# A change to a kernel

A Trainium2 kernel in raw Bass for eight cores. Each change is traced through the code before it is run; then its result is given, and at the end why.

## The inputs

From the reference program:

~~~python
D_MODEL = 1024
BATCH = 8
SEQ = 2048
DEPTH = 1
DEC_BATCH = 128
DEC_SEQ = 8
MIX_WIDTH = D_MODEL
GLA_WIDTH = MIX_WIDTH // 2
CONV_CH = MIX_WIDTH - GLA_WIDTH
GLA_HEADS = 4
GLA_DV = GLA_WIDTH // GLA_HEADS
GLA_DK = GLA_DV // 2
GLA_KW = GLA_HEADS * GLA_DK
GATE_RANK = 16
GATE_NORM = 16.0
GLA_CHUNK = 16
CONV_K = 3
D_FF = 4 * D_MODEL
N_MOD = 6
EPS = 1e-6
IN_SIZES = (GLA_KW, GLA_KW, GLA_WIDTH, GATE_RANK, GLA_WIDTH, CONV_CH, CONV_CH, CONV_CH)
D_IN_PROJ = 2 * GLA_KW + 2 * GLA_WIDTH + GATE_RANK + 3 * CONV_CH
def setup_inputs(seed: int = 0) -> dict:
    key = jax.random.key(seed)
    ks = jax.random.split(key, 24)
    nrm = lambda k, s, sc: jax.random.normal(k, s, jnp.float32) * sc
    return {
        "x_prompt": nrm(ks[0], (BATCH, SEQ, D_MODEL), 1.0),
        "x_sample": nrm(ks[1], (DEC_BATCH, DEC_SEQ, D_MODEL), 1.0),
        "state_gla": nrm(ks[2], (DEPTH, DEC_BATCH, GLA_HEADS, GLA_DK, GLA_DV), 0.3),
        "state_conv": nrm(ks[3], (DEPTH, DEC_BATCH, CONV_K - 1, CONV_CH), 1.0),
        "c_prompt": nrm(ks[4], (BATCH, D_MODEL), 1.0),
        "c_sample": nrm(ks[5], (DEC_BATCH, D_MODEL), 1.0),
        "w_ada": nrm(ks[6], (DEPTH, D_MODEL, N_MOD * D_MODEL), 0.5 * D_MODEL ** -0.5),
        "b_ada": nrm(ks[7], (DEPTH, N_MOD * D_MODEL), 0.02),
        "norm1_g": 1.0 + nrm(ks[8], (DEPTH, D_MODEL), 0.02),
        "w_in": nrm(ks[9], (DEPTH, D_MODEL, D_IN_PROJ), D_MODEL ** -0.5),
        "w_gate_up": nrm(ks[10], (DEPTH, GATE_RANK, GLA_KW), GATE_RANK ** -0.5),
        "b_gate": nrm(ks[11], (DEPTH, GLA_KW), 0.02),
        "gla_norm_g": 1.0 + nrm(ks[12], (DEPTH, GLA_WIDTH), 0.02),
        "w_conv": nrm(ks[13], (DEPTH, CONV_K, CONV_CH), CONV_K ** -0.5),
        "w_out": nrm(ks[14], (DEPTH, MIX_WIDTH, D_MODEL), MIX_WIDTH ** -0.5),
        "norm2_g": 1.0 + nrm(ks[15], (DEPTH, D_MODEL), 0.02),
        "w_up": nrm(ks[16], (DEPTH, D_MODEL, D_FF), D_MODEL ** -0.5),
        "w_down": nrm(ks[17], (DEPTH, D_FF, D_MODEL), D_FF ** -0.5),
        "final_g": 1.0 + nrm(ks[18], (D_MODEL,), 0.02),
    }
~~~

## The kernel

This version passes the check below. Parts that the changes do not touch are left out, as marked.

~~~python
from contextlib import ExitStack
import numpy as np
import ml_dtypes
import concourse.bass as bass
import concourse.mybir as mybir
from concourse.bass_utils import run_bass_kernel_spmd
F32 = mybir.dt.float32
BF16 = mybir.dt.bfloat16
AF = mybir.ActivationFunctionType
ALU = mybir.AluOpType
EPS = 1e-6
NCORES = 8
D = 1024
DIN = 3088
DFF = 4096
NE = 8
ESZ = DFF // NE
NT = 17
LAST = NT - 1
NX = 5
NB = 4
SPOS = 9
LAG = 3
NBLK = 9
NU = NBLK * NE
DT = NT + 4
VECS = (1, 0, 2, 4, 3, 5)
VEC_SLOT = {0: 0, 1: 1, 3: 2, 4: 3}
ADA_SLOT = (0, 1, 2, 0, 1, 2, 1, 2, 0, 1, 2, 0)
ADA_USE = [ADA_SLOT[:j + 1].count(ADA_SLOT[j]) for j in range(12)]
MOD_AT = {6: 6, 7: 7, 8: 9, 9: 8, 10: 10, 12: 11}
def V(apobj, dims):
    return bass.AP(apobj.tensor, apobj.offset, [list(apobj.ap[0])] + [list(d) for d in dims])
C_BG, C_WC, C_NG, C_GG, C_BA, C_EP, C_ES, C_SMT = 0, 2, 14, 30, 34, 82, 210, 338
NCF = 354
CB_ID, CB_MP, CB_MS, CB_SP, CB_SS = 0, 128, 256, 384, 640
NCB = 896
# ... lines 38 to 50 left out
    cb[:, CB_MS:CB_MS + 128] = (s <= t) & (s // 8 == t // 8)
    cb[:, CB_SP:CB_SP + 256] = (np.arange(256)[None, :] % 128 != 0)
    cb[:, CB_SS:CB_SS + 256] = (np.arange(256)[None, :] % 8 != 0)
    return cf, cb.astype(ml_dtypes.bfloat16)
def row_of(i):
    return i if i < SPOS else i - 1
def block_tiles(b):
    return [j for j in (2 * b, 2 * b + 1) if j < NT]
SEL_IN = {5: (10, 0), 6: (10, 1), 7: (11, 0), 8: (11, 1)}
def evac_after(u):
    d = u - LAG
    return d // NE if d >= 0 and d % NE == NE - 1 else None
def norms_in(u):
    b, e = u // NE, u % NE
    first, second = (2, 6) if b else (6, 7)
    if e in (first, second) and b + 1 < NBLK:
        j = 2 * (b + 1) + (e == second)
        if j < NT:
            return [NT + j]
    return []
def x_slot(n):
    return n if n < 7 else (n - 7) % NX
def x_use(n):
    return len([m for m in range(n + 1) if x_slot(m) == x_slot(n)])
def late_outs(k):
    return {5: (0, 1, None), 6: (2, 3, 4)}.get(k, (k - 2 if k > 6 else None, None, None))
def pe_order():
    yield "bT", 0
    yield "bT", 1
    yield "mod", 0
    yield "bT", 2
    yield "bT", 3
    yield "mod", 1
    yield "vpart", 0
    yield "mod", 2
    yield "vpart", 1
    yield "mod", 3
    yield "vpart", 2
    yield "vpart", 3
    yield "bgu", 0
    yield "bgu", 1
    for m in range(4):
        yield "bqk", m
    yield "r", 0
    yield "r", 1
    yield "att", 0
    yield "r", 2
    yield "r", 3
    yield "bH", 0
    yield "o", 0
    yield "kv", 0
    for c in (1, 2, 3):
        yield "bH", c
    yield "att", 1
    yield "oT", 0
    yield "T", 4
    yield "bC", 0
    yield "o", 1
    yield "kv", 1
    for c in (1, 2, 3):
        yield "bC", c
    yield "att", 2
    yield "oT", 1
    for k in range(NB, NT):
        head, mid, end = late_outs(k)
        yield "gz", k
        yield "H", k
        if head is not None:
            yield "out", head
        if k > NB:
            yield "att", k - 1
            yield "C", k
        yield "gu", k
        yield "v", k
        if k == NB:
            yield "o", 2
            yield "kv", 2
            yield "mod", 4
            yield "bB", 0
            yield "bB", 1
            yield "mod", 5
            yield "bB", 2
            yield "att", 3
# ... lines 134 to 155 left out
        if k in MOD_AT:
            yield "mod", MOD_AT[k]
        if k == NB:
            yield "B", k
# ... lines 160 to 180 left out
    yield "oT", LAST
    yield "up", 4
    yield "out", LAST
    yield "down", 0
    yield "down", 1
    for u in range(5, NU + LAG):
        if u < NU:
            yield "up", u
            for n in norms_in(u):
                if n < DT:
                    yield "T", n
        if u in SEL_IN:
            yield "sel", SEL_IN[u]
        yield "down", u - LAG
def vparts(q):
    return {0: [(-1, (0,)), (0, (0,)), (1, (0,)), (2, (0,))],
            1: [(-1, (1,)), (0, (1,)), (1, (1,)), (2, (1,)), (3, (0, 1))]}.get(q, [(j, (q,)) for j in range(-1, NB)])
def block_size(u):
    return 128 * len(block_tiles(u // NE))
def fills_of(u):
    return 4 * block_size(u) // 512
BANK = {"gz": 0, "gu": 0, "mod": 0, "v": 1, "oT": 1, "C": 2, "r": 3,
        "att": 4, "o": 4, "qk": 5, "kT": 5, "kv": 5, "B": 6, "T": 7, "H": 7}
UPS = (0, 1, 6, 7)
FIRST = (2, 3, 6, 7, 0)
def bank_uses():
    used, fills = {}, [0] * 8
    ring = [0]
    ring_first = [0]
    def use(key, bank):
        fills[bank] += 1
        used[key] = (bank, fills[bank])
    def next_up():
        ring[0] += 1
        return UPS[(ring[0] - 1) % 4]
    for what, i in pe_order():
        if what == "vpart":
            for j, quarters in vparts(i):
                if 0 in quarters:
                    use(("bgz", 0) if j < 0 else ("v", j), (2, 3, 1, 4, 5)[j + 1])
        elif what == "bgu":
            use((what, i), 6 + i)
        elif what in ("bqk", "bH", "bC", "bB") or (what == "r" and i < NB) or (what == "mod" and i in (4, 5)):
            use((what, i), FIRST[ring_first[0] % 5])
            ring_first[0] += 1
        elif what == "mod" and i < 4:
            use(("mod", i), 0)
        elif what == "bT":
            if i == NB - 1:
                for q in range(4):
                    use(("bT", q), 4 + q)
        elif what == "T":
            bank = 7 if i != NT else 2
            if i > NT + 1:
                bank = next_up()
            use(("T", i), bank)
        elif what == "sel":
            use(("sel", i), next_up() if i[0] >= 10 else {(4, 1): 3, (5, 1): 6}.get(i, 0))
        elif what == "out":
            use(("out", i, 0), 3 if i in (1, 3) else 2)
            use(("out", i, 1), 2 if i in (1, 3) else 3)
        elif what == "att":
            use(("kT", i), 5)
            use(("att", i), 4)
        elif what == "kvs":
            use((what, i), 0 if i == 6 else (5, 1)[i % 2])
        elif what == "up":
            for f in range(fills_of(i)):
                use(("up", i, f), next_up())
        elif what == "down":
            if i % NE == 0:
                for t in range(len(block_tiles(i // NE))):
                    for half in range(2):
# ... lines 254 to 257 left out
def build_program():
    nc = bass.Bass("TRN2", target_bir_lowering=False)
    def din(name, shape, dt=F32):
        return nc.dram_tensor(name, list(shape), dt, kind="ExternalInput").ap()
    def dout(name, shape):
        return nc.dram_tensor(name, list(shape), F32, kind="ExternalOutput").ap()
# ... lines 264 to 285 left out
    x1d = nc.dram_tensor("x1_spill", [NT * 128, D], F32, kind="Internal").ap()
    U = bank_uses()
    with ExitStack() as es:
        E = es.enter_context
        def sb(name, shape, dt=F32):
            return E(nc.sbuf_tensor(name, list(shape), dt))
        def sem(name):
            return E(nc.semaphore(name))
        wmix = sb("wmix", [128, 4224 + 5 * 4096 + 8192], BF16)
        wpre = sb("wpre", [128, 6 * 4096], BF16)
        late = sb("late", [128, 4096])
        w_vg = wmix[:, 0:4224].rearrange("p (k n) -> p k n", k=8)
        mix_chunk = [wmix[:, 4224 + 4096 * i:4224 + 4096 * (i + 1)] for i in range(7)]
        w_H, w_C, w_r, w_B, w_qk = [mix_chunk[i].rearrange("p (k n) -> p k n", k=8) for i in range(5)]
# ... lines 300 to 318 left out
        G = [sb("G_p", [128, D]), sb("G_s", [128, D])]
# ... lines 320 to 367 left out
        ss4 = sb("ss4", [128, 12])
        epsb = sb("epsb", [128, 1])
        eps_ap = epsb[:, 0:1]
        def flat(t):
            return t[:, :, :].rearrange("p a b -> p (a b)")
        aT = [flat(hT[0]), flat(hT[1]), flat(za).bitcast(BF16), flat(zb).bitcast(BF16), flat(hin).bitcast(BF16)]
        pb = [E(nc.psum_tensor(f"pb{i}", [128, 512], F32)) for i in range(8)]
        pbb = [p[:, :].bitcast(BF16) for p in pb]
        ident_b = cst_b[:, CB_ID:CB_ID + 128]
        in_cst, in_cst2, in_cT, in_brow, in_us = sem("in_cst"), sem("in_cst2"), sem("in_cT"), sem("in_b_row"), sem("in_u_s")
        in_ada = [sem(f"in_ada{i}") for i in range(3)]
        in_vg = [sem(f"in_w_vg{i}") for i in range(2)]
        in_H, in_C, in_r, in_B, in_qk = [sem(f"in_w_{n}") for n in ("H", "C", "r", "B", "qk")]
        in_wo = sem("in_w_out")
        in_up = [sem(f"in_up{e}") for e in range(NE)]
        in_dn = [sem(f"in_dn{e}") for e in range(NE)]
        in_x = [sem(f"in_x{i}") for i in range(NX + 2)]
        in_xfirst = [sem(f"in_xfirst{i}") for i in range(NB + 1)]
        out_x = [sem(f"out_x{i}") for i in range(NX + 2)]
        in_sg, in_fg = sem("in_sg"), sem("in_fg")
        out_gs, out_cs, out_cp, out_gp = sem("out_glas"), sem("out_convs"), sem("out_convp"), sem("out_glap")
        full = [sem(f"bank_full{i}") for i in range(8)]
        free = [sem(f"bank_free{i}") for i in range(8)]
        cleared, nbg_neg, c_exp, c_sig, c_silu = [sem(n) for n in ("cleared", "nbg_neg", "c_exp", "c_sig", "c_silu")]
        modpost, qm_clear = sem("modpost"), sem("qm_clear")
        tap_c, tap_b, z_first = sem("tap_c"), sem("tap_b"), sem("z_first")
        sq_done, ln_done, rstd_ready, mod_s = sem("sq_done"), sem("ln_done"), sem("rstd_ready"), sem("mod_s")
        xn_ready, xn_read = sem("xn_ready"), sem("xn_read")
        er_exp, er_ln, er_sig, srr_ready = sem("er_exp"), sem("er_ln"), sem("er_sig"), sem("srr_ready")
        z_a, z_b, z_ab, z_c, z_ready, u_shift, u_state = [sem(n) for n in ("z_a", "z_b", "z_ab", "z_c", "z_ready", "u_shift", "u_state")]
        el_ready, cum_ready, eq_ready, ek_ready = sem("el_ready"), sem("cum_ready"), sem("eq_ready"), sem("ek_ready")
        qin_ready = sem("qin_ready")
        qm_ready, qm_read, km_ready, sg_cast, sg_ready = [sem(n) for n in ("qm_ready", "qm_read", "km_ready", "sg_cast", "sg_ready")]
        o_sq, o_ln, o_rstd = sem("o_sq"), sem("o_ln"), sem("o_rstd")
        S_cast, T_ready = sem("S_cast"), sem("T_ready")
        x1_added, y_added, f_sq, f_ln, f_rstd, fin_done = [sem(n) for n in ("x1_added", "y_added", "f_sq", "f_ln", "f_rstd", "fin_done")]
        relu_done = sem("relu_done")
        y_last, f_half = sem("y_last"), sem("f_half")
        in_T, h2_ready, h2_scaled = [sem(f"in_T{i}") for i in range(2)], sem("h2_ready"), sem("h2_scaled")
        block = E(nc.Block())
        CONSTS_IN = 16 * 3
        def mod_bc(slot):
            return V(modT[:, slot, 0, 1:2], [[17, 8], [1, 16], [0, 8]])
        def by_seq(v):
            return v.rearrange("p (k s t) -> p k s t", k=8, s=16)
        def part(i):
            return slice(128 * i, 128 * (i + 1))
        def h_dst(n, kc):
            if n < NB:
                return hTb[:, kc, part(n)]
            if n < NT:
                return hT[n % 2][:, kc, :]
            j = n - NT
            return h2T[(j // 2) % 2][:, kc, (j % 2) * 128:(j % 2 + 1) * 128]
        def v_of(i):
            return v_b4[:, 512 * i:512 * (i + 1)] if i < NB else v_bf[i % 2]
        def sr_of(i):
            return f5[:, 512 * i:512 * (i + 1)] if i < NB else sr[i % 2]
        def er_of(i):
            return flat(hin) if i < NB and i % 2 else er[:, :]
        def mix_of(i, kc):
            return mixTb[:, kc, part(i)] if i < NB else mixT[i % 2][:, kc, :]
        def qin_of(i, hh):
            return qinb[hh][:, :, part(i)] if i < NB else qinz[hh]
        def kin_of(i):
            return kinb[:, :, part(i)] if i < NB else kin
        def eq_last(i, c):
            t = 512 * c + 128 * i + 127
            return eqb[:, t:t + 1] if i < NB else eq[i % 2][:, c, 127:128]
        def gates(i):
            return 1 if i < NB else i - NB + 2
        def qins(i):
            return 2 * (i - NB + 1)
        def conv_no(i):
            return i - NB + 1
        U_SHIFTS = LAST - NB + 1
        def h2_tile(j):
            return h2T[(j // 2) % 2][:, :, (j % 2) * 128:(j % 2 + 1) * 128]
        def transposed(n):
            return in_T[n % 2], 16 * len([m for m in range(DT, n + 1) if m % 2 == n % 2])
        def h2_count(j):
            return len([m for m in range(DT - NT, j + 1) if m != SPOS])
        RELU = {}
        FILLS = [(u, f) for u in range(NU) for f in range(fills_of(u))]
        for u, f in FILLS:
            RELU[u, f] = len(RELU) + 1
        def tensor_program(pe):
            def filled(key):
                pe.wait_ge(full[U[key][0]], U[key][1])
            def emptied(key):
                pe.wait_ge(free[U[key][0]], U[key][1])
            def take(key):
                b, n = U[key]
                if n > 1:
                    pe.wait_ge(free[b], n - 1)
                return b
            def group(b, out, lhsT, rhs, nk, signal=True):
                for kc in range(nk):
                    m = pe.matmul(out, lhsT=lhsT(kc), rhs=rhs(kc), start=(kc == 0), stop=(kc == nk - 1))
                if signal:
                    m.then_inc(full[b], 1)
            def by_feature(key, w, h):
                b = take(key)
                for j in range(4):
                    group(b, pb[b][:, j * 128:(j + 1) * 128], lambda kc: w[:, kc, j * 128:(j + 1) * 128],
                          lambda kc: h[:, kc, :], 8, j == 3)
            for what, i in pe_order():
                if what == "mod":
                    b = take(("mod", i))
                    pe.wait_ge(c_silu, 1)
                    a = ada[ADA_SLOT[i]]
# ... lines 479 to 482 left out
                                  lambda kc: scT[:, kc, :], 8, h == 3)
                    else:
                        group(b, pb[b][0:17, 0:512], lambda kc: scT[:, kc, :], lambda kc: a[:, kc, :], 8)
                elif what == "sel":
                    j, g = i
                    b = take(("sel", i))
                    emptied(("mod", j))
                    pe.wait_ge(in_brow, 64 if j >= 10 else 32)
                    esel = cst_f[0:18, C_EP:C_EP + 128] if g == 0 else cst_f[0:18, C_ES:C_ES + 128]
                    pe.matmul(pb[b][:, :], lhsT=esel, rhs=modc[j % 2][:, :], start=True, stop=True).then_inc(full[b], 1)
                elif what == "bT":
                    pe.wait_ge(in_cst, CONSTS_IN)
                    pe.wait_ge(xn_ready, i + 1)
                    for kc in range(8):
                        c0 = (kc % 2) * 512 + i * 128
                        t = pe.transpose(out=pbb[4 + kc // 2][:, c0:c0 + 128], in_=xn[i % 2][:, kc * 128:(kc + 1) * 128], identity=ident_b)
                        if i == NB - 1 and kc % 2:
                            t.then_inc(full[4 + kc // 2], 1)
                    if i < NB - 1:
                        t.then_inc(xn_read, 1)
                elif what == "T":
                    b = take(("T", i))
                    pe.wait_ge(in_cst, CONSTS_IN)
                    pe.wait_ge(xn_ready, i + 1)
                    for kc in range(8):
                        t = pe.transpose(out=pbb[b][:, kc * 128:(kc + 1) * 128], in_=xn[i % 2][:, kc * 128:(kc + 1) * 128],
                                         identity=ident_b)
                    t.then_inc(full[b], 1)
                elif what == "gz":
                    b = take(("gz", i))
                    pe.wait_ge(in_vg[1], 16)
                    if i == SPOS:
                        pe.wait_ge(mod_s, 1)
                    else:
                        emptied(("T", i))
                    group(b, pb[b][0:16, 0:128], lambda kc: w_vg[:, kc, 512:528], lambda kc: hT[i % 2][:, kc, :], 8)
                elif what == "vpart":
                    pe.wait_ge(in_vg[i // 2], 16)
                    emptied(("bT", i))
                    for j, quarters in vparts(i):
                        key = ("bgz", 0) if j < 0 else ("v", j)
                        b = take(key) if 0 in quarters else U[key][0]
                        for q in quarters:
                            for kc in (2 * q, 2 * q + 1):
                                if j < 0:
                                    m = pe.matmul(pb[b][0:16, :], lhsT=w_vg[:, kc, 512:528], rhs=hTb[:, kc, :], start=(kc == 0), stop=(kc == 7))
                                else:
                                    m = pe.matmul(pb[b][:, :], lhsT=h_dst(j, kc), rhs=w_vg[:, kc, 0:512], start=(kc == 0), stop=(kc == 7))
                        if i == 3:
                            m.then_inc(full[b], 1)
                elif what == "bgu":
                    b = take((what, i))
                    emptied(("bgz", 0))
                    pe.wait_ge(in_cst, CONSTS_IN)
                    pe.matmul(pb[b][:, :], lhsT=wg_sb[0:16, i * 128:(i + 1) * 128], rhs=gzb, start=True, stop=True).then_inc(full[b], 1)
                elif what in ("bqk", "bH", "bC", "bB"):
                    w, arrived = {"bqk": (w_qk, in_qk), "bH": (w_H, in_H), "bC": (w_C, in_C), "bB": (w_B, in_B)}[what]
                    pe.wait_ge(arrived, 16)
                    b = take((what, i))
                    group(b, pb[b][:, :], lambda kc: w[:, kc, i * 128:(i + 1) * 128], lambda kc: hTb[:, kc, :], 8)
                elif what == "H":
                    pe.wait_ge(in_H, 16)
                    by_feature(("H", i), w_H, hT[i % 2])
                elif what == "C":
                    pe.wait_ge(in_C, 16)
                    by_feature(("C", i), w_C, hT[i % 2])
                elif what == "B":
                    pe.wait_ge(in_B, 16)
                    by_feature(("B", i), w_B, hT[i % 2])
                elif what == "qk":
                    pe.wait_ge(in_qk, 16)
                    by_feature(("qk", i), w_qk, hT[i % 2])
                elif what == "gu":
                    b = take(("gu", i))
                    for c in range(2):
                        m = pe.matmul(pb[b][:, 128 + c * 128:256 + c * 128], lhsT=wg_sb[0:16, c * 128:(c + 1) * 128],
                                      rhs=gz_sb, start=True, stop=True)
                    m.then_inc(full[b], 1)
                elif what == "v":
                    b = take(("v", i))
                    group(b, pb[b][:, :], lambda kc: h_dst(i, kc), lambda kc: w_vg[:, kc, 0:512], 8)
                elif what == "r":
                    b = take(("r", i))
                    pe.wait_ge(in_r, 16)
                    group(b, pb[b][:, :], lambda kc: h_dst(i, kc), lambda kc: w_r[:, kc, :], 8)
                elif what == "att":
                    b = take(("kT", i))
# ... lines 570 to 579 left out
                    for h in range(4):
                        m = pe.matmul(pb[b][:, h * 128:(h + 1) * 128], lhsT=kin_of(i)[:, h // 2, :], rhs=qin_of(i, h % 2)[:, h // 2, :],
                                      start=True, stop=True)
                    m.then_inc(full[b], 1)
                elif what == "o":
# ... lines 585 to 591 left out
                    for h in range(4):
                        ocol = pb[b][:, h * 128:(h + 1) * 128]
                        m = pe.matmul(ocol, lhsT=attm[:, h, :], rhs=v_of(i)[:, h * 128:(h + 1) * 128], start=True, stop=False)
                        if i != SPOS:
                            m = pe.matmul(ocol, lhsT=qin_of(i, h % 2)[:, h // 2, :], rhs=S_bf[:, h // 2, :], start=False, stop=True)
                        else:
                            pe.wait_ge(qm_ready, h + 1)
# ... lines 599 to 603 left out
                elif what == "kv":
                    emptied(("kT", i))
                    b = take(("kv", i))
                    for h in range(4):
                        c, hh = h // 2, h % 2
                        m = pe.matmul(pb[b][hh * 64:(hh + 1) * 64, c * 128:(c + 1) * 128], lhsT=kin_tok[:, h * 64:(h + 1) * 64],
                                      rhs=v_of(i)[:, h * 128:(h + 1) * 128], start=True, stop=True)
                    m.then_inc(full[b], 1)
                elif what == "kvs":
                    b = take((what, i))
                    for q in (2 * i, 2 * i + 1):
                        pe.wait_ge(km_ready, q + 1)
                        for h in range(4):
                            c, hh = h // 2, h % 2
                            c0 = (q % 2) * 256 + c * 128
                            m = pe.matmul(pb[b][hh * 64:(hh + 1) * 64, c0:c0 + 128], lhsT=km[:, q % 8, h * 64:(h + 1) * 64],
                                          rhs=v_of(SPOS)[:, h * 128:(h + 1) * 128], start=True, stop=True)
                    m.then_inc(full[b], 1)
                elif what == "oT":
# ... lines 623 to 634 left out
                elif what == "up":
                    b8, e = i // NE, i % NE
                    T = block_size(i)
# ... lines 638 to 645 left out
                        if b8 == SPOS // 2:
                            pe.wait_ge(mod_s, 2)
                    per = 512 // T
                    for f in range(fills_of(i)):
                        b = take(("up", i, f))
                        for q in range(per):
                            fc = f * per + q
                            group(b, pb[b][:, q * T:(q + 1) * T], lambda kc: wup_sb[e][:, kc, fc * 128:(fc + 1) * 128],
                                  lambda kc: h2T[b8 % 2][:, kc, 0:T], 8, q == per - 1)
                elif what == "down":
                    b8, e = i // NE, i % NE
                    T = block_size(i)
                    if b8 == 0:
                        pe.wait_ge(in_dn[e], 16)
                    for f in range(fills_of(i)):
                        emptied(("up", i, f))
                    parts = [(i, t, half) for t in range(len(block_tiles(b8))) for half in range(2)]
                    if i == NU - 2:
                        parts = [(i, 0, 0)]
                    elif i == NU - 1:
                        parts = [(i, 0, 0), (i - 1, 0, 1), (i, 0, 1)]
                    for u, t, half in parts:
                        e = u % NE
                        key = ("down", b8, t, half)
                        b = take(key) if e == 0 else U[key][0]
                        for kc in range(4):
                            m = pe.matmul(pb[b][:, :], lhsT=aT[u % 5][:, kc * T + t * 128:kc * T + t * 128 + 128],
                                          rhs=wdn_sb[e][:, kc, half * 512:(half + 1) * 512],
                                          start=(e == 0 and kc == 0), stop=(e == NE - 1 and kc == 3))
                        if e == NE - 1:
                            m.then_inc(full[b], 1)
        def act_order():
            yield "silu", 0
            for n in range(4):
                yield "sq", n
            yield "bT", 1
            yield "bT", 3
            yield "sq", 4
            yield "bgz", 0
            yield "v", 0
            yield "bgu", 0
            yield "v", 1
            yield "bln", 0
            yield "v", 2
            yield "beq", 0
            yield "v", 3
            yield "r", 0
            yield "r", 1
            yield "kT", 0
            yield "r", 2
            yield "r", 3
            yield "bH", 0
            yield "bH", 1
            yield "o", 0
            yield "bH", 2
            yield "bH", 3
            yield "kT", 1
            yield "oT", 0
            yield "o", 1
            yield "kT", 2
            yield "oT", 1
            for k in range(NB, NT):
                if k > NB:
                    yield "oT", k - 2
                yield "gz", k
                yield "H", k
                if k == SPOS:
                    yield "sg_cast", 0
                if k == LAST:
                    yield "sq", NT + 1
                if k > NB:
                    yield "kT", k - 1
                yield "gu", k
# ... lines 719 to 760 left out
        def scalar_program(act):
            def filled(key):
                act.wait_ge(full[U[key][0]], U[key][1])
            def emptied(key):
                act.wait_ge(free[U[key][0]], U[key][1])
            fins = 0
            for what, i in act_order():
# ... lines 768 to 776 left out
                    filled(("sel", i))
                    b = U["sel", i][0]
                    if j == 10 and g == 0:
                        emptied(("out", LAST, 0))
                        emptied(("out", LAST, 1))
                    act.activation(out=G[g][:, (j % 2) * 512:(j % 2 + 1) * 512], in_=pb[b][:, :], func=AF.Copy).then_inc(free[b], 1)
                elif what == "sg_cast":
                    act.wait_ge(in_sg, 16)
                    for g in range(4):
                        act.activation(out=Ssbf[:, 4 * g:4 * g + 4, :, :], in_=sg[:, 4 * g:4 * g + 4, :, :], func=AF.Copy).then_inc(sg_cast, 1)
                elif what == "sq":
                    c = 3 * (i % 2)
                    if i <= NB:
                        act.wait_ge(in_xfirst[i], 16)
                    else:
                        act.wait_ge(in_x[x_slot(i)], 16 * (x_use(i) - (x_slot(i) <= NB)))
                    if i == 0:
                        act.wait_ge(cleared, 1)
                    elif i == NB + 1:
                        filled(("bT", 3))
                    elif 1 < i < NB + 1:
                        act.wait_ge(xn_read, i - 1)
                    elif i >= DT + 2:
                        act.wait_ge(*transposed(i - 2))
                    elif i > 1:
                        filled(("T", i - 2))
                    act.activation(out=xn[i % 2][:, :], in_=xr[x_slot(i)], func=AF.Square, accum_out=ss[:, c:c + 1]).then_inc(sq_done, 1)
                    act.wait_ge(sq_done, i + 1)
                    act.activation(out=ss[:, c + 1:c + 2], in_=ss[:, c:c + 1], func=AF.Ln, scale=1.0 / D, bias=eps_ap).then_inc(ln_done, 1)
                    act.wait_ge(ln_done, i + 1)
                    act.activation(out=ss[:, c + 2:c + 3], in_=ss[:, c + 1:c + 2], func=AF.Exp, scale=-0.5).then_inc(rstd_ready, 1)
                elif what == "bT":
                    b = U["bT", i][0]
                    act.wait_ge(modpost, 2 * i + 2)
                    emptied(("mod", i))
                    filled(("bT", i))
                    for kc in (2 * i, 2 * i + 1):
                        a = act.activation(out=hTb[:, kc, :], in_=pbb[b][:, (kc % 2) * 512:(kc % 2 + 1) * 512], func=AF.Identity,
                                           scale=modT[:, 0, kc, 0:1], bias=modT[:, 1, kc, 0:1])
                    a.then_inc(free[b], 1)
                elif what == "bgz":
                    filled((what, i))
                    b = U[what, i][0]
                    act.activation(out=gzb, in_=pb[b][0:16, :], func=AF.Copy).then_inc(free[b], 1)
                elif what == "bgu":
                    act.wait_ge(nbg_neg, 1)
                    for c in range(2):
                        filled(("bgu", c))
                        b = U["bgu", c][0]
                        act.activation(out=elb[:, 512 * c:512 * (c + 1)], in_=pb[b][:, :], func=AF.Exp,
                                       scale=-1.0, bias=nbg[:, c:c + 1]).then_inc(free[b], 1)
                elif what == "bln":
                    emptied(("bgu", 0))
                    emptied(("bgu", 1))
                    act.activation(out=elb, in_=elb, func=AF.Ln, bias=1.0).then_inc(el_ready, 1)
                elif what == "beq":
                    act.wait_ge(cum_ready, 1)
                    act.activation(out=eqb, in_=cumb, func=AF.Exp, scale=-1.0 / 16).then_inc(eq_ready, 1)
                    act.activation(out=ekb, in_=cumb, func=AF.Exp, scale=1.0 / 16).then_inc(ek_ready, 1)
                elif what == "km":
                    emptied(("kT", SPOS))
                    if i == 0:
                        act.wait_ge(x1_added, 2 * SPOS)
                        act.wait_ge(in_cst2, 32)
                    if i >= 4:
                        filled(("kvs", i - 4))
                    for q in (2 * i, 2 * i + 1):
                        act.activation(out=km[:, q % 8, :], in_=kin_tok, func=AF.Copy,
                                       scale=cst_f[:, C_SMT + q:C_SMT + q + 1]).then_inc(km_ready, 1)
                elif what == "bH":
                    filled((what, i))
                    b = U[what, i][0]
                    act.activation(out=z_b4[:, i, :], in_=pb[b][:, :], func=AF.Copy).then_inc(free[b], 1)
                elif what == "gz":
                    filled(("gz", i))
                    act.activation(out=gz_sb, in_=pb[0][0:16, 0:128], func=AF.Copy).then_inc(free[0], 1)
# ... lines 853 to 926 left out
                elif what == "relu":
                    for f in range(fills_of(i)):
# ... lines 929 to 936 left out
                        else:
                            emptied(("up", *FILLS[n - 3]))
                        act.activation(out=rl[(n - 1) % 2], in_=pb[b][:, :], func=AF.Relu).then_inc(relu_done, 1)
                elif what == "fin" and i == LAST:
                    x = xr[x_slot(NT + i)]
                    act.wait_ge(fin_done, LAST - 1)
                    act.wait_ge(y_added, 2 * LAST + 1)
                    act.activation(out=xn[0][:, 0:512], in_=x[:, 0:512], func=AF.Square, scale=1.0 / 32, accum_out=ss[:, 0:1]).then_inc(f_sq, 1)
                    act.wait_ge(f_sq, LAST + 1)
                    act.activation(out=ss[:, 1:2], in_=ss[:, 0:1], func=AF.Identity, bias=eps_ap).then_inc(f_half, 1)
                    act.wait_ge(y_last, 1)
                    act.activation(out=xn[0][:, 512:1024], in_=x[:, 512:1024], func=AF.Square, scale=1.0 / 32, accum_out=ss[:, 2:3]).then_inc(f_sq, 1)
                    act.wait_ge(f_sq, LAST + 2)
                    act.wait_ge(f_half, 1)
                    act.activation(out=ssf[:, 1:2], in_=ss[:, 2:3], func=AF.Ln, bias=ss[:, 1:2]).then_inc(f_ln, 1)
                    act.wait_ge(f_ln, LAST + 1)
                    act.activation(out=ssf[:, 2:3], in_=ssf[:, 1:2], func=AF.Exp, scale=-0.5).then_inc(f_rstd, 1)
                elif what == "fin":
                    c = 3 * (i % 2)
                    x = xr[x_slot(NT + i)]
                    last = max(n for n in range(NT, min(NT + 2 * (i // 2) + 4, 2 * NT)) if n % 2 == 0)
                    if last < DT:
                        filled(("T", last))
                    else:
                        act.wait_ge(*transposed(last))
                    act.wait_ge(y_added, 2 * (i + 1))
                    if i >= 2:
                        act.wait_ge(fin_done, i - 1)
                    act.activation(out=xn[0][:, :], in_=x, func=AF.Square, accum_out=ssf[:, c:c + 1]).then_inc(f_sq, 1)
                    act.wait_ge(f_sq, i + 1)
                    act.activation(out=ssf[:, c + 1:c + 2], in_=ssf[:, c:c + 1], func=AF.Ln, scale=1.0 / D, bias=eps_ap).then_inc(f_ln, 1)
                    act.wait_ge(f_ln, i + 1)
                    act.activation(out=ssf[:, c + 2:c + 3], in_=ssf[:, c + 1:c + 2], func=AF.Exp, scale=-0.5).then_inc(f_rstd, 1)
        def dve_order():
            yield "silu", 0
            yield "xn", 0
            yield "xn", 1
            yield "xn", 2
            yield "xn", 3
            for q in range(4):
                yield "modc", q
                yield "modpost", q
                if q % 2 == 0:
                    yield "bT", q
            yield "xn", 4
            yield "bscan", 0
            for m in range(4):
                yield "bqk", m
            yield "r", 0
            yield "r", 1
            yield "att", 0
            yield "r", 2
            yield "r", 3
            yield "S", 0
            yield "og", 0
            yield "att", 1
            yield "T", 4
            yield "bC", 0
            yield "bC", 1
            yield "S", 1
            yield "bC", 2
            yield "og", 1
            yield "bC", 3
            yield "att", 2
            for c in range(4):
                yield "bz", c
            for k in range(NB, NT):
                head, mid, end = late_outs(k)
                if k == NB:
                    yield "scan", k
                    yield "S", 2
                    yield "modc", 4
                    yield "bB", 0
                    yield "og", 2
                    yield "bB", 1
                    yield "modc", 5
                    yield "bB", 2
                    yield "att", 3
                    yield "bB", 3
# ... lines 1016 to 1088 left out
        def vector_program(dve):
            def filled(key):
                dve.wait_ge(full[U[key][0]], U[key][1])
            def emptied(key):
                dve.wait_ge(free[U[key][0]], U[key][1])
            tmp_read = [None, None]
            def take_tmp(half):
                if tmp_read[half]:
                    dve.wait_ge(*tmp_read[half])
            for what, i in dve_order():
# ... lines 1099 to 1105 left out
                elif what == "modc":
                    filled(("mod", i))
                    b = U["mod", i][0]
                    if i < 4:
                        for v in range(2):
# ... lines 1111 to 1122 left out
                elif what == "modpost":
                    slot, kcs, last = (0, slice(2 * i, 2 * i + 2), i) if i < 4 else (2, slice(0, 8), 7)
                    n = kcs.stop - kcs.start
                    c0 = C_NG + slot * 4 + kcs.start
                    emptied(("mod", last))
                    if i == 4:
                        emptied(("mod", last - 1))
                    dve.tensor_scalar(out=modT[:, slot, kcs, :], in0=modT[:, slot, kcs, :], scalar1=1.0, scalar2=None,
                                      op0=ALU.add).then_inc(modpost, 1)
# ... lines 1132 to 1139 left out
                elif what == "T" and i >= DT:
                    dve.wait_ge(modpost, 10)
                    for j in (8, 9):
                        emptied(("mod", j))
                    dve.wait_ge(*transposed(i))
                    if i == NT + SPOS:
                        for half in range(2):
                            take_tmp(half)
                            tmp_read[half] = (mod_s, 2)
                        dve.tensor_tensor(out=by_seq(tmpG[:, :]), in0=h2_tile(SPOS).rearrange("p k (s t) -> p k s t", s=16), in1=mod_bc(2),
                                          op=ALU.mult).then_inc(h2_scaled, 1)
                    else:
                        for kc in range(8):
                            d = dve.tensor_scalar(out=h_dst(i, kc), in0=h_dst(i, kc), scalar1=modT[:, 2, kc, 0:1],
                                                  scalar2=modT[:, 3, kc, 0:1], op0=ALU.mult, op1=ALU.add)
                        d.then_inc(h2_ready, 1)
                elif what == "T":
                    b = U["T", i][0]
                    dve.wait_ge(modpost, 8 if i < NT else 10)
                    for j in (2, 3):
                        emptied(("mod", j if i < NT else 6 + j))
                    if i > NT + 3:
                        filled(("up", NE * ((i - NT) // 2 - 2) + NE - 1, 1))
                    filled(("T", i))
                    sc, sh = (0, 1) if i < NT else (2, 3)
                    if i in (SPOS, NT + SPOS):
                        for half in range(2):
                            take_tmp(half)
                            tmp_read[half] = (mod_s, 1 if i < NT else 2)
                        dve.tensor_tensor(out=by_seq(tmpG[:, :]), in0=by_seq(pbb[b]), in1=mod_bc(sc), op=ALU.mult).then_inc(free[b], 1)
                    else:
                        for kc in range(8):
                            d = dve.tensor_scalar(out=h_dst(i, kc), in0=pbb[b][:, kc * 128:(kc + 1) * 128], scalar1=modT[:, sc, kc, 0:1],
                                                  scalar2=modT[:, sh, kc, 0:1], op0=ALU.mult, op1=ALU.add)
                        d.then_inc(free[b], 1)
                elif what == "bT":
                    b = U["bT", i][0]
                    dve.wait_ge(modpost, 2 * i + 2)
                    emptied(("mod", i))
                    filled(("bT", i))
                    for kc in (2 * i, 2 * i + 1):
                        d = dve.tensor_scalar(out=hTb[:, kc, :], in0=pbb[b][:, (kc % 2) * 512:(kc % 2 + 1) * 512], scalar1=modT[:, 0, kc, 0:1],
                                              scalar2=modT[:, 1, kc, 0:1], op0=ALU.mult, op1=ALU.add)
                    d.then_inc(free[b], 1)
                elif what == "bscan":
                    dve.wait_ge(el_ready, 1)
                    dve.wait_ge(in_cst2, 32)
                    for q in range(4):
                        d = dve.tensor_tensor_scan(out=cumb[:, 256 * q:256 * (q + 1)], data0=cst_b[:, CB_SP:CB_SP + 256],
                                                   data1=elb[:, 256 * q:256 * (q + 1)], initial=0.0, op0=ALU.mult, op1=ALU.add)
                    d.then_inc(cum_ready, 1)
                elif what == "bqk":
                    filled((what, i))
                    b = U[what, i][0]
                    c = i % 2
                    if i < 2:
                        dve.wait_ge(eq_ready, 1)
                        dve.wait_ge(cleared, 7)
                        for hh in range(2):
                            ps = slice(hh * 64, (hh + 1) * 64)
                            d = dve.scalar_tensor_tensor(out=qinb[hh][ps, c, :], in0=pb[b][ps, :], scalar=0.125,
                                                         in1=eqb[ps, 512 * c:512 * (c + 1)], op0=ALU.mult, op1=ALU.mult)
                        d.then_inc(free[b], 1)
                    else:
                        dve.wait_ge(ek_ready, 1)
                        dve.tensor_tensor(out=kinb[:, c, :], in0=pb[b][:, :], in1=ekb[:, 512 * c:512 * (c + 1)], op=ALU.mult).then_inc(free[b], 1)
                elif what == "bC":
                    filled((what, i))
                    emptied(("bH", i))
                    b = U[what, i][0]
                    dve.tensor_tensor(out=u_b4[:, i, :], in0=pb[b][:, :], in1=z_b4[:, i, :], op=ALU.mult).then_inc(free[b], 1)
                elif what == "bz":
                    dve.wait_ge(tap_c, i + 1)
                    dve.scalar_tensor_tensor(out=z_b4[:, i, 1:512], in0=u_b4[:, i, 0:511], scalar=wc[:, 1, i:i + 1], in1=z_b4[:, i, 1:512],
                                             op0=ALU.mult, op1=ALU.add).then_inc(tap_b, 1)
                    dve.wait_ge(tap_b, i + 1)
                    dve.scalar_tensor_tensor(out=z_b4[:, i, 2:512], in0=u_b4[:, i, 0:510], scalar=wc[:, 0, i:i + 1], in1=z_b4[:, i, 2:512],
# ... lines 1217 to 1311 left out
                elif what == "sqr":
                    T = block_size(i)
                    for f in range(fills_of(i)):
                        b = U["up", i, f][0]
                        n = RELU[i, f]
                        dve.wait_ge(relu_done, n)
                        dve.scalar_tensor_tensor(out=aT[i % 5][:, f * 512:(f + 1) * 512], in0=pb[b][:, :], scalar=0.0,
                                                 in1=rl[(n - 1) % 2], op0=ALU.max, op1=ALU.mult).then_inc(free[b], 1)
# ... lines 1320 to 1412 left out
        def gpsimd_program(pool):
            def filled(key):
                pool.wait_ge(full[U[key][0]], U[key][1])
            def emptied(key):
                pool.wait_ge(free[U[key][0]], U[key][1])
            def load_ada(j):
                if j == 8:
                    filled(("out", NB - 1, 1))
                elif j >= 3:
                    filled(("mod", max(m for m in range(j) if ADA_SLOT[m] == ADA_SLOT[j])))
                pool.dma_start(out=pre_chunk[ADA_SLOT[j]], in_=w_ada[j]).then_inc(in_ada[ADA_SLOT[j]], 16)
            for what, i in pool_order():
# ... lines 1425 to 1537 left out
                elif what == "load":
# ... lines 1539 to 1543 left out
                    elif i == ("up", 3):
                        filled(("mod", 11))
                    elif i in (("dn", 0), ("dn", 1)):
                        filled(("mod", 9 + e))
                    elif i == ("up", 4):
                        filled(("H", LAST))
# ... lines 1550 to 1574 left out
            def filled(key):
                sp.wait_ge(full[U[key][0]], U[key][1])
            def emptied(key):
                sp.wait_ge(free[U[key][0]], U[key][1])
# ... lines 1579 to 1591 left out
            def store_x1(j):
                sp.wait_ge(x1_added, 2 * (j + 1))
                sp.dma_start(out=x1d[j * 128:(j + 1) * 128, :], in_=xr[x_slot(j)]).then_inc(out_x[x_slot(j)], 16)
            def transpose(n):
                sp.wait_ge(xn_ready, n + 1)
                filled(("up", NE * ((n - NT) // 2 - 2) + NE - 1, 1))
                sp.dma_start_transpose(out=h2_tile(n - NT), in_=xn[n % 2][:, :]).then_inc(in_T[n % 2], 16)
            def load_brow(j):
                sp.dma_start(out=modc[j % 2][17:18, :], in_=b_row[:, j * 512:(j + 1) * 512]).then_inc(in_brow, 16)
# ... lines 1601 to 1672 left out
_CACHE = {}
# ... lines 1674 to 1728 left out
~~~

## The check

Each version is built for the chip and then run in the instruction-level simulator with its race detector on. The run must end, and the outputs must be finite and agree with the reference within bounds. A version can fail by a data race, a semaphore race, a deadlock, NaN or inf, wrong values, a read of memory that it has not written, or a refusal by the build. The simulator fills memory that was never written with NaN and refuses most reads of bytes that still belong to an earlier tile. The race detector takes semaphore waits and drains, with what follows from them, as order. Queue order serves between TensorE's matmuls and transposes, except in the row-tile case below; on another engine it does not order a compute instruction's write after an earlier compute instruction's read, whatever the distance. It also counts as data races, when nothing orders them, two engines on one PSUM bank and 32-partition quadrant, reads included; two matmuls from different row tiles of one tiling mode into one bank and quadrant; and two Pool instructions in which different Q7 cores both read or both write the same 16 partitions, the cores being counted from each operand's start partition. A wait on an engine's compute instruction covers its earlier compute instructions. Most reads of SBUF or PSUM bytes last written under another tensor's name are refused, padding included.

## Change 1, to the kernel above

~~~diff
--- before.py
+++ after.py
@@ -84,6 +84,7 @@
     yield "vpart", 0
     yield "mod", 2
     yield "vpart", 1
+    yield "warm", 40
     yield "mod", 3
     yield "vpart", 2
     yield "vpart", 3
@@ -214,6 +215,8 @@
         ring[0] += 1
         return UPS[(ring[0] - 1) % 4]
     for what, i in pe_order():
+        if what == "warm":
+            continue
         if what == "vpart":
             for j, quarters in vparts(i):
                 if 0 in quarters:
@@ -516,6 +519,10 @@
                     else:
                         emptied(("T", i))
                     group(b, pb[b][0:16, 0:128], lambda kc: w_vg[:, kc, 512:528], lambda kc: hT[i % 2][:, kc, :], 8)
+                elif what == "warm":
+                    emptied(("mod", 2))
+                    for n in range(i):
+                        pe.matmul(pb[0][:, 256:512], lhsT=h_dst(0, 0), rhs=w_vg[:, 0, 0:256], start=True, stop=True)
                 elif what == "vpart":
                     pe.wait_ge(in_vg[i // 2], 16)
                     emptied(("bT", i))
@@ -679,7 +686,7 @@
             for n in range(4):
                 yield "sq", n
             yield "bT", 1
-            yield "bT", 3
+            yield "bT", 2
             yield "sq", 4
             yield "bgz", 0
             yield "v", 0
@@ -976,7 +983,7 @@
             for q in range(4):
                 yield "modc", q
                 yield "modpost", q
-                if q % 2 == 0:
+                if q in (0, 3):
                     yield "bT", q
             yield "xn", 4
             yield "bscan", 0
~~~

### Trace

1. The diff, in order.
   - `pe_order` gains `yield "warm", 40` between `vpart 1` and `mod 3`.
   - `bank_uses` skips `warm`, so it gets no fill number.
   - `tensor_program` gains a branch: a wait on `free` for `("mod", 2)`, then 40 matmuls into `pb[0][:, 256:512]` from `hTb` and `w_vg`.
   - `act_order` swaps `bT 3` for `bT 2`.
   - `dve_order` runs `bT` for q in (0, 3), not (0, 2). This touches PSUM banks 6 and 7, `free[6]`, `free[7]` and `hTb` slices kc 4 to 7.

2. Fill counts of bank 0. `use(("mod", i), 0)` for i = 0..3 gives fills 1, 2, 3, 4. `bT` uses banks 4 to 7, and `vpart` uses banks 2, 3, 1, 4, 5. The `continue` keeps `warm` out, and its matmuls carry no `then_inc`, so `full[0]` still reaches 4 at the last matmul of `mod 3`. `mod 3` takes the bank at `free[0] >= 3`. The counts agree.

3. Can a warm matmul meet a reader of bank 0? `emptied(("mod", 2))` is `free[0] >= 3`. Its increments come from DVE `modc`, whose body is partly left out; the printed `take` expects one increment per fill. DVE reads bank 0 next in `modc 3`, after `full[0] >= 4`. That increment sits on a matmul behind all 40 in the PE queue, and the Trainium skill states that matmuls complete in program order. No overlap remains.

4. Do the warm writes spoil an accumulation? By the Trainium skill's PSUM page, a first matmul clears the written-bits of its whole 2 KiB bank in the quadrants it writes. The groups open across `warm` are those of `vpart 1`, in banks 2, 3, 1, 4 and 5. In bank 0, `mod 2` has been evacuated and `mod 3` opens with `start=(kc == 0)`. Nothing partial sits in bank 0.

5. Warm operands. `h_dst(0, 0)` is `hTb[:, 0, 0:128]`, bf16, written by DVE `bT 0` (kc 0, 1); `vpart 0` has already waited `emptied(("bT", 0))` on PE. `w_vg[:, 0, 0:256]` lies in a 528-wide row; `vpart 0` waited `in_vg[0] >= 16`. The output is 128 by 256 fp32, 1 KiB within one bank. All 40 use K = 128, a single row tile, so queue order serves between them. Legal and written.

6. Does the new PE wait close a cycle? It needs DVE `modc 2`, which needs `mod 2` on PE, yielded before `vpart 1`. Ahead of `modc 2`, DVE runs `bT 0`, `modc 1` and `modpost 1`, fed by PE's `bT` transposes and `mod 0`, `mod 1`, all earlier. `vpart 1` needs ACT `bT 1`, which waits `modpost >= 4`, given by `modpost 1`. No cycle there.

7. ACT `bT 2`: `modpost >= 6`, `free[0] >= 3`, `full[6] >= 1`. DVE reaches six after `modpost 2`, without needing ACT `bT 2`. It reads `modT` kc 4, 5, which `modpost 2` finished, and writes `hTb` kc 4, 5. `vpart 2` then waits `free[6] >= 1`.

8. DVE `bT 3`: waits `modpost >= 8`, `free[0] >= 4`, `full[7] >= 1`. `modc 3` needs PE `mod 3`, which stands before `vpart 2`, so PE is not held by ACT or DVE in a loop. `vpart 3` waits `free[7] >= 1`, met by DVE. Each of the four `bT` items still appears exactly once across both engines.

9. Is `free[6]` or `free[7]` now met by different increments? The first increment comes from ACT or DVE alone. The next fills, `bgu 0` and `bgu 1`, take the banks only after `free >= 1`, so the second increment follows the first. ACT on bank 6 and DVE on bank 7 do not share a bank.

10. ACT formerly had `modpost >= 8` before `sq 4`; now it has 6. Does `sq 4` lean on that? It writes `xn[0]` and `ss` columns 0 to 2, and waits `xn_read >= 3`, given by PE's transposes 0, 1, 2. Transpose 2 followed `xn_ready >= 3`, so DVE's reading of tile 2's statistic is covered. `bgz` waits `full[2]`, incremented after `vpart 3`, which followed `free[7] >= 1` from DVE. The lost order is regained there.

11. Buffer overlays of `hTb` are among the left-out lines and are not judged. `xn 4` follows `bT 3` on DVE and needs `rstd_ready` from `sq 4`; that waits for nothing after DVE `modpost 2`.

12. No fault was found. The riskiest new access is the 40 writes to bank 0 beside DVE's `modc 2` reads; `emptied(("mod", 2))` closes it. A pass is forecast, with the unseen `modc` lines as the remaining doubt.

Verdict before the run: it passes the check (chance of passing: 90 in 100).

### Result

The version passed the check.

## Why change 1 passed

A near version failed with a data race:

~~~text
PsumBankConflict: PSUM bank conflict (core 0): DVE READ(pb7) and the earlier Activation READ(pb7) both use PSUM bank 7, partitions 0-31, and nothing orders them: the earlier instruction is Activation instruction #18 and engine DVE is only synchronized with Activation instructions through #17.
Prior Instruction I-7984 : ACT Activation out=[dt.bfloat16@h2T_set+3072:[[4096, 128], [1, 512]]] in=[dt.bfloat16@pb7_set:[[1024, 128], [1, 512]], dt.float32@modT_set+238:[[544, 128], [1, 1]], dt.float32@modT_set+102:[[544, 128], [1, 1]], 0] func=ActivationFunctionType.Identity  update:S[bT_half]++1
[cut]
~~~

From that version to this one:

~~~diff
--- before.py
+++ after.py
@@ -405,5 +405,5 @@
         S_cast, T_ready = sem("S_cast"), sem("T_ready")
         x1_added, y_added, f_sq, f_ln, f_rstd, fin_done = [sem(n) for n in ("x1_added", "y_added", "f_sq", "f_ln", "f_rstd", "fin_done")]
-        relu_done, bT_half = sem("relu_done"), sem("bT_half")
+        relu_done = sem("relu_done")
         y_last, f_half = sem("y_last"), sem("f_half")
         in_T, h2_ready, h2_scaled = [sem(f"in_T{i}") for i in range(2)], sem("h2_ready"), sem("h2_scaled")
@@ -525,6 +525,4 @@
                         pe.matmul(pb[0][:, 256:512], lhsT=h_dst(0, 0), rhs=w_vg[:, 0, 0:256], start=True, stop=True)
                 elif what == "vpart":
-                    if i == 3:
-                        pe.wait_ge(bT_half, 1)
                     pe.wait_ge(in_vg[i // 2], 16)
                     emptied(("bT", i))
@@ -689,5 +687,5 @@
                 yield "sq", n
             yield "bT", 1
-            yield "bT", 3
+            yield "bT", 2
             yield "sq", 4
             yield "bgz", 0
@@ -820,8 +818,8 @@
                     emptied(("mod", i))
                     filled(("bT", i))
-                    for kc in (2 * i, 2 * i + 1) if i < 3 else (6,):
+                    for kc in (2 * i, 2 * i + 1):
                         a = act.activation(out=hTb[:, kc, :], in_=pbb[b][:, (kc % 2) * 512:(kc % 2 + 1) * 512], func=AF.Identity,
                                            scale=modT[:, 0, kc, 0:1], bias=modT[:, 1, kc, 0:1])
-                    a.then_inc(free[b] if i < 3 else bT_half, 1)
+                    a.then_inc(free[b], 1)
                 elif what == "bgz":
                     filled((what, i))
@@ -986,5 +984,5 @@
                 yield "modc", q
                 yield "modpost", q
-                if q != 1:
+                if q in (0, 3):
                     yield "bT", q
             yield "xn", 4
@@ -1187,5 +1185,5 @@
                     emptied(("mod", i))
                     filled(("bT", i))
-                    for kc in (2 * i, 2 * i + 1) if i < 3 else (7,):
+                    for kc in (2 * i, 2 * i + 1):
                         d = dve.tensor_scalar(out=hTb[:, kc, :], in0=pbb[b][:, (kc % 2) * 512:(kc % 2 + 1) * 512], scalar1=modT[:, 0, kc, 0:1],
                                               scalar2=modT[:, 1, kc, 0:1], op0=ALU.mult, op1=ALU.add)
~~~

The split of `bT` work between ACT and DVE is where this could most easily break. In the passing version each of the four transposed banks has one evacuating engine: `U["bT", q]` is bank 4 + q, ACT runs `bT` 1 and 2, and DVE runs 0 and 3. Both loops are `for kc in (2 * i, 2 * i + 1):`, so both halves of bank 7 are read by DVE alone, and `a.then_inc(free[b], 1)` or `d.then_inc(free[b], 1)` reports a bank that is finished.

The near version split `bT` 3: ACT read kc 6 and DVE read kc 7. Those are different columns of the same bank. Both engines waited for `modpost`, `mod` and `bT`, and neither waited for the other's read of bank 7; `bT_half` was awaited only by PE, before `vpart` 3. The message names exactly this pair, a DVE READ and an Activation READ of pb7, partitions 0-31, with the ACT instruction updating `bT_half`.

The deciding rule is in the check's text and the Trainium skill's PSUM page: two engines may not use one bank and 32-partition quadrant at once, reads included.

The warm matmuls into bank 0 are kept behind DVE's `mod 2` evacuation by `emptied(("mod", 2))`, and `full[0]` from `mod 3` follows them.

On a chip. No chip run of this version is shown, and a pass in the simulator leaves that open.

The trace in hindsight. The forecast was right. Step 9 decided it: "ACT on bank 6 and DVE on bank 7 do not share a bank."

Step 4 is right in its count of open groups: "The groups open across `warm` are those of `vpart 1`, in banks 2, 3, 1, 4 and 5." `vparts(1)` covers j = -1 to 3, giving those five banks, all with quarter 1; that recounts correctly. 

Steps 2, 3 and 6 lean on the left-out `modc` body for the count on `free[0]`; step 11 leaves `hTb` overlays open. The pass settles both for the simulator. Step 10's regained order through `full[2]` holds: bank 2 is `bgz`, signalled at `vpart` 3.

To carry over. When PSUM evacuation is divided between ACT and DVE, check that each bank and quadrant has one engine, or that semaphore waits and drains, with what follows from them, order the two; different columns of one bank are not enough, even for reads.
